# A change to a kernel

A Trainium2 kernel in raw Bass. Each change is traced through the code before it is run; then its result is given, and at the end why.

## The inputs

From the reference program:

~~~python
D_MODEL = 1024
BATCH = 1
SEQ = 256
DEPTH = 2
DEC_BATCH = 1
DEC_SEQ = 256
PAST_LEN = 128
PLE_DIM = 256
N_MIXERS = 2
N_MLA_LAYERS = (DEPTH + 1) // 2
N_GDN_LAYERS = DEPTH // 2
MLA_HEADS = 8
MLA_NOPE_DIM = 128
MLA_ROPE_DIM = 64
MLA_V_DIM = 128
MLA_Q_LORA = 256
MLA_KV_LORA = 128
MLA_IN_DIM = MLA_Q_LORA + MLA_KV_LORA + MLA_ROPE_DIM
ROPE_THETA = 10000.0
Q_BLOCK = 128
GDN_HEADS = 8
GDN_DK = 128
GDN_DV = 128
GDN_CONV = 5
GDN_CHUNK = 64
GDN_QKV_DIM = 2 * GDN_HEADS * GDN_DK + GDN_HEADS * GDN_DV
GDN_IN_DIM = GDN_QKV_DIM + GDN_HEADS * GDN_DV + 4 * GDN_HEADS
N_EXPERTS = 16
D_EXPERT = 1024
EC_CAPACITY_FACTOR = 2
NORM_EPS = 1e-6
kernel_name = 'hybrid_mla_gdn_ec_encoder'
~~~

The reference program's inputs, by name, type and shape:

~~~text
x_prompt: float32 [1, 256, 1024]
x_sample: float32 [1, 256, 1024]
p_prompt: float32 [2, 1, 256, 256]
p_sample: float32 [2, 1, 256, 256]
norm_mix_g: float32 [2, 1024]
norm_ffn_g: float32 [2, 1024]
norm_ple_g: float32 [2, 1024]
final_norm_g: float32 [1024]
mla_w_in: float32 [1, 1024, 448]
mla_q_norm_g: float32 [1, 256]
mla_w_qb: float32 [1, 256, 1536]
mla_kv_norm_g: float32 [1, 128]
mla_w_kvb: float32 [1, 128, 2048]
mla_w_out: float32 [1, 1024, 1024]
gdn_w_in: float32 [1, 1024, 4128]
gdn_conv_w: float32 [1, 5, 3072]
gdn_A_log: float32 [1, 2, 8]
gdn_dt_bias: float32 [1, 2, 8]
gdn_norm_g: float32 [1, 128]
gdn_w_out: float32 [1, 1024, 1024]
moe_w_router: float32 [2, 1024, 16]
moe_w_gate: float32 [2, 16, 1024, 1024]
moe_w_up: float32 [2, 16, 1024, 1024]
moe_w_down: float32 [2, 16, 1024, 1024]
ple_w_proj: float32 [2, 256, 1024]
ple_w_gate: float32 [2, 1024, 1024]
~~~

## The kernel

This version passes the check below. Parts that the changes do not touch are left out, as marked.

~~~python
from contextlib import ExitStack
import numpy as np
import concourse.bass as bass
from concourse import mybir
P = 128
F32 = mybir.dt.float32
U32 = mybir.dt.uint32
ALU = mybir.AluOpType
ACT = mybir.ActivationFunctionType
AX_X = mybir.AxisListType.X
D = 1024
KD = D // P
NS = 2
SEQ = 256
T = NS * SEQ
NJ = T // P
NT = SEQ // P
# ... lines 18 to 21 left out
LAT = QL + KVL + ROPE
SCALE = (NOPE + ROPE) ** -0.5
PLE = 256
NE = 16
FE = 1024
CAP = 2 * SEQ // NE
NSLOT = 8
SLOTW = 4096
HALF = 512
GRP = 4
NQ = NE // GRP
# ... lines 33 to 39 stand in the diff
ROW_MIX, ROW_FFN, ROW_PLE, ROW_QN, ROW_KVN = 0, 16, 32, 48, 50
ROW_GDN = 51
NROWS = 52
GH = 8
CONV = 5
GQKV = 3 * D
# ... lines 46 to 55 left out
class Stage:
    def __init__(self, sem, name, n, readers, before=None):
        self.name, self.n, self.readers = name, n, readers
        self.filled = before.filled if before else sem(name + "_in_psum")
        self.read = before.read if before else {r: sem(f"{name}_read_{r}") for r in dict.fromkeys(readers)}
# ... lines 61 to 71 left out
        before = [x for x in range(i % len(self.readers)) if self.readers[x] == r]
# ... lines 73 to 97 left out
def trunk_kernel(nc, x_prompt, x_sample, p_prompt, p_sample, norm_mix_g, norm_ffn_g, norm_ple_g,
# ... lines 99 to 102 left out
    with ExitStack() as ctx:
        def sb(name, shape, dt=F32):
            return ctx.enter_context(nc.sbuf_tensor(name, shape, dt))
        def sem(name):
            return ctx.enter_context(nc.semaphore(name))
# ... lines 108 to 110 left out
        xn = sb("xn", [P, NJ, D])
        xt = sb("xt", [P, KD, T])
        work = sb("work", [P, D])
        ident = sb("ident", [P, P])
        ones = sb("ones", [P, P])
        diag32 = sb("diag32", [P, 32])
        gains = sb("gains", [P, 64])
        ffn_gains = sb("ffn_gains", [P, 4, 4])
        ss = sb("ss", [P, 32])
        rs = sb("rs", [P, 32])
# ... lines 121 to 126 stand in the diff
        cs = sb("cs", [P, 2, NT, ROPE // 2])
        wr = sb("wr", [P, KD, 2, NE])
        tri = sb("tri", [P, 4, P])
        hid_t = sb("hid_t", [P, 2, 4, P])
        blocks = sb("blocks", [P, 2 * LEVELS, 32], mybir.dt.uint8)
        conv_w = sb("conv_w", [P, CONV * 24])
# ... lines 133 to 136 left out
        psum = ctx.enter_context(nc.psum_tensor("banks", [P, NBANK, HALF], F32))
        def slot(n, k, w):
            return ring[:, n, 0:k * w].rearrange("p (k w) -> p k w", k=k)
# ... lines 140 to 155 left out
        qrr = xt[:, 4:8, :].rearrange("p k t -> p (k t)").rearrange("p (j w) -> p j w", j=NJ)
        ot = xt[:, :, :]
        flat_x = xn[:, :, :].rearrange("p j d -> p (j d)")
        mo_t1, mo_t2 = (flat_x[:, 2048 * a:2048 * a + 2048].rearrange("p (k w) -> p k w", k=4) for a in range(2))
        mo_s1, mo_s2 = (misc[:, 1024 * a:1024 * a + 1024].rearrange("p (k t) -> p k t", k=4) for a in range(2))
        mo_p1, mo_q, mo_w = (misc[:, o:o + 1024].rearrange("p (t w) -> p t w", t=NT) for o in (2816, 3840, 4864))
# ... lines 162 to 168 stand in the diff
        sg, hid = work[:, 0:HALF], work[:, HALF:D]
        aff = fac[:, 0, :, :].rearrange("p j e -> p (j e)").rearrange("p (n s e) -> p n s e", n=NT, s=NS)
# ... lines 171 to 174 left out
        soft = work[:, 640:704].rearrange("p (j e) -> p j e", j=NJ)
        topv = sb("topv", [32, CAP])
# ... lines 177 to 183 stand in the diff
            return ring[:, ple_slot(l, 0), 2048:3072].rearrange("p (j w) -> p j w", j=NJ)
        def ptt(l):
# ... lines 186 to 237 left out
        def stage(name, n, readers, add=True, before=None):
# ... lines 239 to 314 left out
        def piece(kind, n, kh):
            if kind == "down":
                return (6 * n + 8 if n < NE - 1 else NPIECE - 2) + kh
            first = 6 * n - 2 if n else 0
            return first + (2 if kind == "up" else 0) + kh
# ... lines 320 to 328 stand in the diff
        def last_user(r):
            return max(x for x in range(NPIECE) if slot_of(0, x) == place(0, r))
        def nth_load(l, m):
            return sum(slot_of(l, x) == slot_of(l, m) for x in range(m + 1))
        def ple_slot(l, n):
            return place(l, 2 + n)
        PER_LAYER = {"p_t_in_psum": 2, "p_t_read": 2, "pp_in_psum": 8, "pp_read": 8,
                     "gather_in_psum": 4 * NQ, "gather_read_act": 2 * NQ, "gather_read_dve": 2 * NQ,
# ... lines 337 to 342 stand in the diff
        for l in range(2):
# ... lines 344 to 393 left out
            L.s_pg = stage("ple_gate", 14, ["act"] * 2 + ["dve"] * 12, before=L.s_pxt)
# ... lines 395 to 407 stand in the diff
        soft_e, soft_n = sem("router_exp"), sem("router_softmax")
        top_done, onehot_done, gcol_in, gcol_done = sem("top_done"), sem("onehot_done"), sem("gcol_in_psum"), sem("gcol_done")
        gdn_in, alog_in = sem("w_ba_in"), sem("alog_in")
        conv_done, silu_q, sq16 = (sem(x) for x in ("conv_done", "qkv_silu", "head_squares"))
        sums_done, kfac_done, lb_done = sem("sums_done"), sem("k_factors"), sem("beta_log")
        ba_exp, ba_dve, fac_done = sem("ba_exp"), sem("ba_dve"), sem("factors")
        w_comb_done, x_comb_dve, x_comb_pool = sem("weight_sums"), sem("token_sums_dve"), sem("token_sums_pool")
        gm_done, atm_done, m32_done, mc_done, u1_init, t1_done, uf_done, t64_done, zeroed = (
            sem(x) for x in ("gm_done", "masked_decay", "m_blocks_done", "m_compact_done", "u_init", "t_level_done",
                             "u_spread_done", "t64_done", "core_zeroed"))
        mo_weights, mo_tokens, mo_pool, mo_added = (sem(x) for x in ("out_weight_sums", "out_token_sums", "out_added_pool", "out_added"))
        o_sq, o_sum, o_sqrt, gated = sem("o_squares"), sem("o_sums"), sem("o_sqrt"), sem("gated")
        gdn_out1_in = sem("gdn_out1_in")
        fg_in = sem("fg_in")
# ... lines 422 to 428 stand in the diff
        for n, key in enumerate(["w_lat", "w_qb", "w_kvb", "w_mo0", "w_mo1"]):
            take(key, n)
# ... lines 431 to 437 stand in the diff
            use[f"ple_p{l}"] = (loaded[ple_slot(l, 0)], 16 * count[ple_slot(l, 0)])
# ... lines 439 to 442 left out
        expert_w = {"gate": moe_w_gate, "up": moe_w_up, "down": moe_w_down}
# ... lines 444 to 447 left out
        norm_no = {n: i for i, n in enumerate(norms)}
        @block.sync
        def _(sp):
            for j in range(NJ):
                x = (x_prompt, x_sample)[j // NT]
                sp.dma_start(h[:, j, :], x[0, (j % NT) * P:(j % NT + 1) * P, :]).then_inc(x_in[j], 16)
            wl = mla_w_in[0].rearrange("(k p) n -> p k n", p=P)
            sp.dma_start(w_lat[:, 0:4, :], wl[:, 0:4, :]).then_inc(lat_in, 16)
            sp.dma_start(w_lat[:, 4:8, :], wl[:, 4:8, :]).then_inc(loaded[0], 16)
            sp.dma_start(w_qb, mla_w_qb[0].rearrange("(k p) n -> p k n", p=P)).then_inc(loaded[1], 16)
            sp.dma_start(w_kvb, mla_w_kvb[0]).then_inc(loaded[2], 16)
            wo = mla_w_out[0].rearrange("(k p) n -> p k n", p=P)
            for f in range(2):
                sp.dma_start(w_mo[f], wo[:, :, f * HALF:(f + 1) * HALF]).then_inc(loaded[3 + f], 16)
            def load_piece(l, m):
                if m < 4:
                    kind, n = ("gate", "up")[m // 2], 0
                elif m >= NPIECE - 2:
                    kind, n = "down", NE - 1
                else:
                    n = (m - 4) // 6 + 1
                    kind = ("gate", "up", "down")[(m - 4) % 6 // 2]
                    n -= kind == "down"
                kh = m % 2
                slot_n = slot_of(l, m)
# ... lines 473 to 483 stand in the diff
                if l == 1:
                    sp.wait_ge(moe_sem["w_used"], NPIECE)
                    wi = gdn_w_in[0].rearrange("(k p) n -> p k n", p=P)
                    sp.dma_start(wba[:, :, :], wi[:, :, 4 * D:4 * D + 32]).then_inc(gdn_in, 16)
                    for u in range(8):
                        if u >= 2:
                            v = u - 2
                            sp.wait_ge(*(s_qkv.full(part_no(v, P4) + 1) if v < 6 else s_z.full(4 * (v - 5))))
                        sp.dma_start(slot(6 + u % 2, KD, HALF), wi[:, :, u * HALF:(u + 1) * HALF]).then_inc(loaded[6 + u % 2], 16)
                    wo = gdn_w_out[0].rearrange("(k p) n -> p k n", p=P)
                    sp.wait_ge(*core["d"].full(16))
                    sp.dma_start(gw_out[1], wo[:, :, HALF:D]).then_inc(gdn_out1_in, 16)
                    sp.wait_ge(*core["z6"].full(QS))
                    sp.dma_start(gw_out[0], wo[:, :, 0:HALF]).then_inc(loaded[2], 16)
# ... lines 498 to 501 left out
                else:
# ... lines 503 to 519 stand in the diff
                        for s, x in enumerate((p_prompt, p_sample)):
                            sp.dma_start(pin(l)[:, NT * s:NT * s + NT, :],
                                         x[l, 0].rearrange("(j p) d -> p j d", p=P)).then_inc(loaded[n], 16)
                    sp.wait_ge(moe_sem["w_used"], user_before(m) + 1 + L.done["w_used"])
                    load_piece(l, m)
                wg = ple_w_gate[l].rearrange("(k p) n -> p k n", p=P)
                for f in range(2):
                    sp.wait_ge(moe_sem["w_used"], last_user(4 + f) + 1 + L.done["w_used"])
                    n = ple_slot(l, 2 + f)
                    sp.dma_start(slot(n, KD, HALF), wg[:, :, f * HALF:(f + 1) * HALF]).then_inc(loaded[n], 16)
                if l == 1:
                    sp.wait_ge(moe_sem["scat_in_psum"], 8 * NQ + L.done["scat_in_psum"])
                    sp.dma_start(fg, final_norm_g.partition_broadcast(P)).then_inc(fg_in, 16)
            for j in range(NJ):
                y = (y_prompt, y_sample)[j // NT]
                sp.wait_ge(out_ready, j + 1)
                sp.dma_start(y[0, (j % NT) * P:(j % NT + 1) * P, :], xn[:, j, :]).then_inc(out_done, 16)
            sp.wait_ge(out_done, 16 * NJ)
        @block.gpsimd
        def _(pool):
# ... lines 540 to 546 left out
            link(pool.affine_select(out=ident[:, :], in_=ident[:, :], compare_op=ALU.not_equal, fill=1.0,
                                    base=0, pattern=[[-1, P]], channel_multiplier=1))
            pool.sem_inc(ident_done, 1)
            link(pool.memset(diag32[:, :], 0.0))
            for g in range(4):
                link(pool.affine_select(out=diag32[:, :], in_=diag32[:, :], compare_op=ALU.not_equal, fill=1.0,
                                        base=-32 * g, pattern=[[-1, 32]], channel_multiplier=1))
# ... lines 554 to 693 left out
        def added(eng, name, j, f):
            i = norm_no[name]
            prev = norms[i - 1] if i else None
            if prev is None:
                eng.wait_ge(x_in[j], 16)
# ... lines 699 to 705 left out
            elif prev in ("ffn0", "ffn1"):
                eng.wait_ge(moe_sem["scat_free"], 8 * NQ * int(prev[3]) + 8 * (NQ - 1) + 2 * j + f + 1)
            else:
                eng.wait_ge(ple_added, 2 * NJ * int(prev[3]) + PLE_ORDER.index((j, f)) + 1)
        def norm_quarters(act, name, sigmoid):
            n = 4 * NJ * norm_no[name]
            def square(j, f):
                added(act, name, j, f)
                act.activation(work[:, f * HALF:(f + 1) * HALF], h[:, j, f * HALF:(f + 1) * HALF], ACT.Square, scale=1.0 / 32,
                               accum_out=half_ss[:, 2 * j + f:2 * j + f + 1]).then_inc(sq_done, 1)
            def with_eps(j, f, count):
                square(j, f)
                act.wait_ge(sq_done, n + count - 1)
                s = half_ss[:, 2 * j + f:2 * j + f + 1]
# ... lines 720 to 726 stand in the diff
                    act.wait_ge(rstd_done, NJ * norm_no[name] + j + 1)
                    dst, src = half(j, 0, name)
                    act.activation(dst, src, ACT.Copy, scale=rstd[:, j:j + 1]).then_inc(xn_act, 1)
# ... lines 730 to 755 left out
        def norm_act(act, name, j):
            i = norm_no[name]
            f_last = 0 if name in ("ffn0", "mix1", "last") and j >= NT else 1
            for f in (1 - f_last, f_last):
                added(act, name, j, f)
                junk = xn[:, j, f * HALF:(f + 1) * HALF] if name[:3] == "ple" else work[:, f * HALF:(f + 1) * HALF]
                s = half_ss[:, 2 * j + f:2 * j + f + 1]
                act.activation(junk, h[:, j, f * HALF:(f + 1) * HALF], ACT.Square, scale=1.0 / 32, accum_out=s).then_inc(sq_done, 1)
                if f != f_last and name[:3] != "ple":
# ... lines 765 to 771 stand in the diff
                act.activation(dst, src, ACT.Copy, scale=rstd[:, j:j + 1]).then_inc(xn_act, 1)
        def normed(name, j):
            return NJ * (norm_no[name] - 1) + j + 1
# ... lines 775 to 779 left out
        def xt_out(eng, which, st, row, from_=None):
# ... lines 781 to 791 left out
        def _(act):
# ... lines 793 to 815 left out
            for j in range(NJ):
                act.wait_ge(*s_lat.full(j + 1))
                row = psum[:, banks.bank(s_lat, j), 0:LAT]
# ... lines 819 to 836 left out
            for i in range(18):
                if i < 16:
# ... lines 839 to 842 left out
                    for qh in range(2):
                        ins = act.activation(prob[:, i % 2, qh * SEQ:(qh + 1) * SEQ],
                                             psum[:, b, qh * SEQ:(qh + 1) * SEQ], ACT.Exp,
                                             bias=rs[:, 16 + 2 * (i % 2) + qh:17 + 2 * (i % 2) + qh], scale=SCALE,
# ... lines 847 to 1068 left out
            for l in LAYERS:
# ... lines 1070 to 1088 left out
                def gather_out(q):
                    for kp in (0, 2):
                        act.wait_ge(moe_sem["gather_in_psum"], 4 * q + kp + 1 + L.done["gather_in_psum"])
                        for k in (2 * kp, 2 * kp + 1):
                            src = psum[:, 6, (k % 2) * 256:(k % 2 + 1) * 256].rearrange("p (s e c) -> p s e c", s=NS, e=GRP)
                            dst = xg[:, q % 2, k, :, :].rearrange("p e (s c) -> p s e c", s=NS)
                            ins = act.activation(dst, src, ACT.Copy, scale=ffn_gain(8 * l + k))
                        ins.then_inc(moe_sem["gather_read_act"], 1)
                def project_out(part):
                    for i in range(4 * part, 4 * part + 4):
# ... lines 1099 to 1104 stand in the diff
                        act.wait_ge(moe_sem["w_used"], piece("gate", ex, 1) + 1 + L.done["w_used"])
                        if ex:
# ... lines 1107 to 1115 stand in the diff
                            project_out(1)
# ... lines 1117 to 1123 stand in the diff
                        if ex == PPE + 1:
                            project_out(0)
                    elif ex % GRP == 2:
                        gather_out(ex // GRP + 1)
# ... lines 1128 to 1138 left out
        def _(pe):
            def turn_xn(st, name, late=None):
                def turn(k, j):
                    if k % 4 == 0:
                        pe.wait_ge(xn_dve if k >= 4 else xn_act, normed(name, j))
# ... lines 1144 to 1326 left out
            def gdn_pe():
# ... lines 1328 to 1341 left out
                for u in range(6):
# ... lines 1343 to 1354 left out
                    if u == 0:
                        pe.wait_ge(ba_dve, 3)
                        banks.claim(pe, s_cum, 0)
                        for a, masks_ in enumerate(((TRI_LE, TRI_GE), (TRI_GT, TRI_LT))):
                            for d in range(2):
                                c0 = 32 * (2 * a + d)
# ... lines 1361 to 1422 left out
                def build_kk(q, a):
                    d, s, n, j = lane(q, a)
                    i, c0, tok = 4 * q + a, GH + 4 * (q // 2), slice(j * P, (j + 1) * P)
# ... lines 1426 to 1430 left out
                def build_qk(q, a):
                    d, s, n, j = lane(q, a)
                    c0, tok = 4 * (q // 2), slice(j * P, (j + 1) * P)
                    four(build_banks, "qk", 4 * q + a, lambda g: qkv[:, GH + c0 + g, tok], lambda g: qkv[:, c0 + g, tok])
                def level_z(q, v):
# ... lines 1436 to 1440 left out
                    for u in range(16):
                        r0, c0 = 32 * (u % 4), P * (u // 4)
# ... lines 1443 to 1517 left out
                def with_state(name, q, a):
                    d, s, n, j = lane(q, a)
                    i, c0 = 4 * (q // 2) + a, (GH if name == "ks" else 0) + 4 * (q // 2)
# ... lines 1521 to 1659 left out
            for l in LAYERS:
# ... lines 1661 to 1685 left out
                def turn_onehot(q):
                    if q == 0:
                        pe.wait_ge(gcol_done, l + 1)
                    elif q == 1:
                        pe.wait_ge(moe_sem["gather_read_dve"], 4 + L.done["gather_read_dve"])
# ... lines 1691 to 1697 stand in the diff
                    for q in range(NQ):
# ... lines 1699 to 1705 stand in the diff
                    for kp in kps:
                        if q and kp < 2:
                            if q >= 2:
                                pe.wait_ge(moe_sem["scat_free"], 8 * (q - 1) + L.done["scat_free"])
# ... lines 1710 to 1715 left out
                        for k in range(2):
                            for s in range(NS):
# ... lines 1718 to 1745 stand in the diff
                    pe.wait_ge(moe_sem["hid_done"], n + 1 + L.done["hid_done"])
                    if n:
                        pe.wait_ge(moe_sem["hid_t_done"], n + L.done["hid_t_done"])
                    for ft in range(4):
                        mm = pe.transpose(psum[:, 4, ft * P:(ft + 1) * P], hid[:, ft * P:(ft + 1) * P], ident[:, :])
                    mm.then_inc(moe_sem["hid_t_in_psum"], 1)
                def scatter(q):
                    if q == 0:
                        L.s_st.wait_read(pe, 3)
                    if q == NQ - 1:
                        pe.wait_ge(moe_sem["hid_done"], NE + L.done["hid_done"])
                    pe.wait_ge(moe_sem["y_read_act"], GRP * (q + 1) + L.done["y_read_act"])
                    pe.wait_ge(moe_sem["y_read_dve"], GRP * (q + 1) + L.done["y_read_dve"])
                    for g in range(8):
                        j, f = g // 2, g % 2
                        if q == NQ - 1 and g >= 2:
                            if g >= 6:
                                pe.wait_ge(moe_sem["scat_free"], 8 * q + g - 5 + L.done["scat_free"])
                        elif g >= 2:
                            pe.wait_ge(moe_sem["scat_free"], 8 * q + g - 1 + L.done["scat_free"])
# ... lines 1766 to 1770 left out
                        else:
                            pe.wait_ge(moe_sem["scat_free"], 8 * q + L.done["scat_free"])
# ... lines 1773 to 1780 left out
                def turn_p():
                    wait_use(pe, f"ple_p{l}")
                    for k in range(2):
                        who = ("act", "dve")[k]
                        pe.wait_ge(moe_sem["gather_read_" + who], 2 * NQ + L.done["gather_read_" + who])
# ... lines 1786 to 1805 left out
                for ex in range(NE + 1):
                    if ex < NE:
                        q, i = ex // GRP, ex % GRP
                        if i == 0 and q:
                            for who in ("act", "dve"):
                                pe.wait_ge(moe_sem["gather_read_" + who], 2 * (q + 1) + L.done["gather_read_" + who])
                        if ex >= 2:
# ... lines 1813 to 1819 stand in the diff
                        if i == 1 and q:
                            scatter(q - 1)
                        if i == 2 and q + 1 < NQ:
# ... lines 1823 to 1826 left out
                        if ex == PPE + 2:
# ... lines 1828 to 1837 stand in the diff
                            pe.wait_ge(onehot_done, 4 * (l + 1))
                            weigh()
                            for q in range(NQ):
                                turn_onehot(q)
                scatter(NQ - 1)
                turn_xn(L.s_pxt, f"ple{l}", (moe_sem["scat_free"], 8 * NQ * (l + 1)))
# ... lines 1844 to 1864 left out
        def _(dve):
# ... lines 1866 to 1869 left out
                dve.wait_ge(dve_link, n[0])
# ... lines 1871 to 1877 stand in the diff
                                             op0=ALU.mult, op1=ALU.mult).then_inc(out_ready, 1)
                else:
                    dst, src = half(j, 1, name)
                    dve.tensor_scalar(dst, src, rstd[:, j:j + 1], None, ALU.mult).then_inc(xn_dve, 1)
                    if name[:3] == "ple" and j < NJ - 1:
                        dst, src = half(j, 0, name)
                        dve.tensor_scalar(dst, src, rstd[:, j:j + 1], None, ALU.mult).then_inc(xn_act, 1)
# ... lines 1885 to 1892 left out
            xt_out(dve, "dve", s_xt0, ROW_MIX)
# ... lines 1894 to 1900 stand in the diff
                side32 = ring[:, 7, 128:192].rearrange("p (a w) -> p a w", a=2)
# ... lines 1902 to 1904 left out
                link(dve.tensor_single_scalar(row, row, 31, ALU.bitwise_and))
                link(dve.tensor_tensor(dif, row, col, ALU.bitwise_xor))
# ... lines 1907 to 1913 left out
            for j in range(NJ):
                dve.wait_ge(lat_sq, 3 * j + 3)
                dve.reciprocal(rs[:, 4 + 2 * j:6 + 2 * j], rs[:, 4 + 2 * j:6 + 2 * j]).then_inc(lat_rstd, 1)
                dve.wait_ge(lat_rstd, j + 1)
                row = psum[:, banks.bank(s_lat, j), 0:LAT]
                dve.tensor_scalar(lat[:, j, 0:QL], row[:, 0:QL], rs[:, 4 + 2 * j:5 + 2 * j], None, ALU.mult)
                dve.tensor_scalar(lat[:, j, QL:QL + KVL], row[:, QL:QL + KVL], rs[:, 5 + 2 * j:6 + 2 * j], None, ALU.mult).then_inc(lat_norm, 1)
                dve.tensor_scalar(lat[:, j, QL + KVL:LAT], row[:, QL + KVL:LAT], rstd[:, j:j + 1], None, ALU.mult).then_inc(s_lat.freed(j)[0], 1)
# ... lines 1922 to 2043 left out
            def gdn_dve():
# ... lines 2045 to 2340 left out
                for i in range(2 * NJ):
                    j, f = i // 2, i % 2
                    dve.wait_ge(*s_go.full(i + 1))
                    hv = h[:, j, f * HALF:(f + 1) * HALF]
# ... lines 2345 to 2348 left out
            for l in LAYERS:
# ... lines 2350 to 2357 left out
                dve.tensor_tensor(soft, lg, rs[:, 12:16].unsqueeze(2).to_broadcast([P, NJ, NE]), ALU.subtract).then_inc(soft_n, 1)
# ... lines 2359 to 2381 left out
                for t in range(NT):
                    dve.wait_ge(*L.s_ib.full(t + 1))
                    dve.tensor_tensor(rank.rearrange("p (s n) e -> p s n e", s=NS)[:, :, t, :],
                                      picked[:, t, :].rearrange("p (s e) -> p s e", s=NS),
# ... lines 2386 to 2396 stand in the diff
                    for i in range(GRP):
# ... lines 2398 to 2400 left out
                    for q in range(1, NQ, 2):
# ... lines 2402 to 2406 left out
                def gather_out(q):
                    for kp in (1, 3):
                        dve.wait_ge(moe_sem["gather_in_psum"], 4 * q + kp + 1 + L.done["gather_in_psum"])
                        for k in (2 * kp, 2 * kp + 1):
                            src = psum[:, 7, (k % 2) * 256:(k % 2 + 1) * 256].rearrange("p (s e c) -> p s e c", s=NS, e=GRP)
# ... lines 2412 to 2414 left out
                def scatter_add(q):
                    for g in range(8):
# ... lines 2417 to 2423 stand in the diff
                            s = half_ss[:, 2 * j:2 * j + 1]
                            dve.tensor_scalar(s, s, EPS, None, ALU.add).then_inc(sq_done, 1)
# ... lines 2426 to 2428 left out
                for ex in range(NE + 1):
# ... lines 2430 to 2442 left out
                                dve.tensor_copy(ptt(l)[:, k, :], psum[:, 6 + k, :]).then_inc(moe_sem["p_t_read"], 1)
                    if ex:
# ... lines 2445 to 2452 stand in the diff
                dve.wait_ge(moe_sem["scat_free"], 8 * NQ + L.done["scat_free"])
# ... lines 2454 to 2464 left out
                def gated_add(j, f):
                    n = PLE_ORDER.index((j, f)) + 1 + 8 * l
                    dve.wait_ge(ple_sig, n)
                    b, hv = ple_block(j, f), h[:, j, f * HALF:(f + 1) * HALF]
                    link(dve.tensor_tensor(b, b, pp(l)[:, j, f * HALF:(f + 1) * HALF], ALU.mult))
                    dve.tensor_tensor(hv, hv, b, ALU.add).then_inc(ple_added, 1)
                L.s_pxt.wait_read(dve, KD - 1)
                dve.wait_ge(moe_sem["pp_read"], 8 + L.done["pp_read"])
                dve.wait_ge(moe_sem["w_used"], NPIECE * (l + 1))
# ... lines 2474 to 2534 left out
~~~

## The check

Each version is built for the chip and then run in the instruction-level simulator with its race detector on. The run must end, and the outputs must be finite and agree with the reference within bounds. A version can fail by a data race, a semaphore race, a deadlock, NaN or inf, wrong values, a read of memory that it has not written, or a refusal by the build. The simulator fills memory that was never written with NaN and refuses most reads of bytes that still belong to an earlier tile.

## Change 1, to the kernel above

~~~diff
--- before.py
+++ after.py
@@ -33,7 +33,7 @@
 NTOK = NS * CAP
 NPIECE = 6 * NE
 NARROW = 60
-EXTRA = 8
+EXTRA, SECOND, THIRD, AGAIN = 8, 9, 10, 19
 PPE = 10
 LAYERS = range(2)
 NBANK = 8
@@ -121,6 +121,7 @@
         eps = sb("eps", [P, 1])
         half_ss = sb("half_ss", [P, 2 * NJ + 1])
         rstd = sb("rstd", [P, NJ])
+        rms = sb("rms", [P, NJ])
         pick = sb("pick", [P, 4, 32])
         sums = sb("sums", [P, NJ, 16])
         kfac = sb("kfac", [P, 2, NJ, GH])
@@ -162,7 +163,8 @@
         def h_part(s, t, f):
             return h[:, NT * s + t, f * HALF:(f + 1) * HALF]
         rows = misc[0:64, 5632:5760]
-        oh = xt[:, 0:4, :]
+        flat_k = xt[:, :, :].rearrange("p k t -> p (k t)")
+        oh = flat_k[:, 0:2048].rearrange("p (q j c) -> p q j c", q=NQ, j=NJ)
         sc = xt[:, 4:8, :].rearrange("p q (j t) -> p q j t", j=NJ)
         xg = misc[:, 0:4096].rearrange("p (b k e c) -> p b k e c", b=2, k=KD, e=GRP)
         ybuf = misc[:, 4096:6144].rearrange("p (s d) -> p s d", s=NS)
@@ -177,7 +179,9 @@
         ramp = sb("ramp", [P, CAP])
         gcol = sb("gcol", [P, NQ, NS])
         first_down = misc[:, 2048:6144].rearrange("p (k w) -> p k w", k=4)
-        second_down = xt[:, 4:8, :].rearrange("p k t -> p (k t)").rearrange("p (k w) -> p k w", k=2)
+        second_rows = flat_k[:, 1024:4096].rearrange("p (k w) -> p k w", k=3)
+        second_last = (flat_k[:, 512:1024], hid_t[:, 1, :, :].rearrange("p a w -> p (a w)"))
+        third_gate = h[:, :, :]
         def w_proj(l):
             return ring[:, ple_slot(l, 0), 0:2048].rearrange("p (k w) -> p k w", k=2)
         def pin(l):
@@ -320,9 +324,11 @@
         def place(l, r):
             return (6, 7, 0, 1, 2, 5, 3, 4)[r % NSLOT] if l == 0 else (r + 3) % NSLOT
         def slot_of(l, m):
-            if m == EXTRA:
-                return NSLOT
-            n = {EXTRA + 1: 9, EXTRA + 2: 8}.get(m, m - (m > EXTRA))
+            if EXTRA <= m <= THIRD:
+                return NSLOT + m - EXTRA
+            if m == AGAIN:
+                return NSLOT + THIRD - EXTRA
+            n = m + 2 if m < EXTRA else m - 1 if m < AGAIN else m - 2
             return place(l, n if n < NARROW else (4, 5, 6, 7, 0, 1)[(n - NARROW) % 6])
         def user_before(m):
             return max(x for x in range(m) if slot_of(0, x) == slot_of(0, m))
@@ -337,6 +343,8 @@
                      "w_used": NPIECE, "silu_done": NE, "hid_done": NE, "hid_t_in_psum": NE, "hid_t_done": NE,
                      "y_read_act": NE, "y_read_dve": NE, "scat_in_psum": 8 * NQ, "scat_free": 8 * NQ}
         moe_sem = {n: sem(n) for n in PER_LAYER}
+        def down_bank(n):
+            return 4 if n == NE - 1 else 5
         def scatter_bank(q, g):
             return g - 2 if q == NQ - 1 and 2 <= g < 6 else 6 + g % 2
         lay = []
@@ -395,13 +403,15 @@
             banks.skip(2)
         lat_in = sem("w_lat_first_half_loaded")
         vec_in, tab_in, out_done = sem("vec_in"), sem("tab_in"), sem("out_done")
-        x_in = [sem(f"x_in{j}") for j in range(NJ)]
+        x_in = [sem(f"rows_in{j}") for j in range(NJ)]
+        last_in = x_in[:3]
+        def rows_in(l):
+            return 16 * (l + 2)
         consts, ident_done = sem("consts"), sem("ident_done")
         act_link, dve_link, pool_link = sem("act_link"), sem("dve_link"), sem("pool_link")
         sq_done, rstd_done, xn_act, xn_dve = sem("sq_done"), sem("rstd_done"), sem("xn_act"), sem("xn_dve")
         lat_sq, lat_rstd = sem("lat_squares"), sem("lat_rstd")
-        loaded = [sem(f"slot{n}_loaded") for n in range(NSLOT)] + [sem("first_down_loaded")]
-        second_in, last_in = sem("second_down_half_loaded"), sem("last_piece_half_loaded")
+        loaded = [sem(f"slot{n}_loaded") for n in range(NSLOT)] + [sem("first_down_loaded"), sem("second_down_loaded"), sem("third_gate_loaded")]
         ple_added, ple_sig = sem("ple_added"), sem("ple_sigmoid")
         soft_max_done, prob_done, prob_scaled = sem("row_max_done"), sem("prob_done"), sem("prob_scaled")
         lat_norm, rope_k, rope_q = sem("lat_norm"), sem("rope_k"), sem("rope_q")
@@ -422,7 +432,7 @@
         out_ready = sem("out_ready")
         block = ctx.enter_context(nc.Block())
         use = {}
-        count = [0] * (NSLOT + 1)
+        count = [0] * (NSLOT + 3)
         def take(key, n):
             count[n] += 1
             use[key] = (loaded[n], 16 * count[n])
@@ -431,7 +441,7 @@
         for l in range(2):
             lay[l].base = list(count)
             for m in range(NPIECE):
-                count[slot_of(l, m)] += 1
+                count[slot_of(l, m)] += 3 if m == SECOND else 1
             for key, n in ((f"ple_p{l}", 0), (f"ple_g0{l}", 2), (f"ple_g1{l}", 3)):
                 take(key, ple_slot(l, n))
             count[ple_slot(l, 0)] += 2
@@ -473,11 +483,19 @@
                 src = expert_w[kind][l, n].rearrange("(a p k) n -> p a k n", a=2, k=4)
                 if m == EXTRA:
                     sp.dma_start(first_down, src[:, kh, :, :]).then_inc(loaded[slot_n], 16)
-                elif m == EXTRA + 1:
-                    sp.dma_start(slot(slot_n, 4, D)[:, 2:4, :], src[:, kh, 2:4, :]).then_inc(loaded[slot_n], 16)
-                elif m == NPIECE - 1:
-                    sp.dma_start(slot(slot_n, 4, D)[:, 0:2, :], src[:, kh, 0:2, :]).then_inc(last_in, 16)
-                    sp.dma_start(slot(slot_n, 4, D)[:, 2:4, :], src[:, kh, 2:4, :]).then_inc(loaded[slot_n], 16)
+                elif m == SECOND:
+                    sp.dma_start(second_rows, src[:, kh, 0:3, :]).then_inc(loaded[slot_n], 16)
+                    for f in range(2):
+                        sp.dma_start(second_last[f], src[:, kh, 3, f * HALF:(f + 1) * HALF]).then_inc(loaded[slot_n], 16)
+                elif m in (THIRD, AGAIN):
+                    sp.dma_start(third_gate, src[:, kh, :, :]).then_inc(loaded[slot_n], 16)
+                elif m >= NPIECE - 2:
+                    sp.dma_start(slot(slot_n, 4, D)[:, 0:2, :], src[:, kh, 0:2, :]).then_inc(last_in[m - NPIECE + 2], 16)
+                    if m == NPIECE - 1:
+                        sp.dma_start(slot(slot_n, 4, D)[:, 2, :], src[:, kh, 2, :]).then_inc(last_in[2], 16)
+                        sp.dma_start(slot(slot_n, 4, D)[:, 3, :], src[:, kh, 3, :]).then_inc(loaded[slot_n], 16)
+                    else:
+                        sp.dma_start(slot(slot_n, 4, D)[:, 2:4, :], src[:, kh, 2:4, :]).then_inc(loaded[slot_n], 16)
                 else:
                     sp.dma_start(slot(slot_n, 4, D), src[:, kh, :, :]).then_inc(loaded[slot_n], 16)
             for l in LAYERS:
@@ -503,17 +521,19 @@
                     frees = [s_av.freed(15)] * NSLOT
                     frees[5] = (gated, 2 * NJ)
                     frees[2] = s_go.full(8)
-                for m in range(NSLOT):
+                for m in ((0, 1, 2, 3, 6, 7, 4, 5), (1, 2, 3, 4, 6, 7, 0, 5))[l]:
                     sp.wait_ge(*frees[slot_of(l, m)])
                     load_piece(l, m)
                 if l == 0:
                     sp.wait_ge(mo_added, 6)
                 load_piece(l, EXTRA)
+                for s in (xn_act, xn_dve):
+                    sp.wait_ge(s, NJ * norm_no[f"ffn{l}"])
+                load_piece(l, THIRD)
                 sp.wait_ge(*L.s_lg.full(1))
-                src = expert_w["down"][l, 0].rearrange("(a p k) n -> p a k n", a=2, k=4)
-                sp.dma_start(second_down, src[:, 1, 0:2, :]).then_inc(second_in, 16)
-                for m in (EXTRA + 2, EXTRA + 1, *range(EXTRA + 3, NPIECE)):
-                    if m == NARROW + 7:
+                load_piece(l, SECOND)
+                for m in range(THIRD + 1, NPIECE):
+                    if m == NARROW + 8:
                         sp.wait_ge(moe_sem["w_used"], last_user(2) + 1 + L.done["w_used"])
                         n = ple_slot(l, 0)
                         sp.dma_start(w_proj(l), ple_w_proj[l].rearrange("(k p) n -> p k n", p=P)).then_inc(loaded[n], 16)
@@ -720,7 +740,7 @@
                 act.activation(s, s, ACT.Identity, bias=eps[:, :]).then_inc(sq_done, 1)
             def root(j, count):
                 act.wait_ge(sq_done, n + count)
-                act.activation(rstd[:, j:j + 1], half_ss[:, 2 * j:2 * j + 1], ACT.Sqrt,
+                act.activation(rms[:, j:j + 1], half_ss[:, 2 * j:2 * j + 1], ACT.Sqrt,
                                bias=half_ss[:, 2 * j + 1:2 * j + 2]).then_inc(sq_done, 1)
             def scaled(j):
                 if name != "last":
@@ -765,7 +785,7 @@
                     act.wait_ge(sq_done, 4 * (NJ * i + j) + 1)
                     act.activation(s, s, ACT.Identity, bias=eps[:, :]).then_inc(sq_done, 1)
             act.wait_ge(sq_done, 4 * (NJ * i + j) + 3)
-            act.activation(rstd[:, j:j + 1], s, ACT.Sqrt, bias=half_ss[:, 2 * j + 1 - f_last:2 * j + 2 - f_last]).then_inc(sq_done, 1)
+            act.activation(rms[:, j:j + 1], s, ACT.Sqrt, bias=half_ss[:, 2 * j + 1 - f_last:2 * j + 2 - f_last]).then_inc(sq_done, 1)
             if name not in ("mix0", "last") and (name[:3] != "ple" or j == NJ - 1):
                 act.wait_ge(rstd_done, NJ * i + j + 1)
                 dst, src = half(j, 0, name)
@@ -1099,6 +1119,10 @@
                         act.wait_ge(moe_sem["pp_in_psum"], i + 1 + L.done["pp_in_psum"])
                         act.activation(pp(l)[:, i // 2, (i % 2) * HALF:(i % 2 + 1) * HALF], psum[:, 6 + i % 2, :],
                                        ACT.Copy).then_inc(moe_sem["pp_read"], 1)
+                def hidden_in(n):
+                    act.wait_ge(moe_sem["hid_t_in_psum"], n + 1 + L.done["hid_t_in_psum"])
+                    act.activation(hid_t[:, n % 2, :, :], psum[:, 4, :].rearrange("p (k c) -> p k c", k=4),
+                                   ACT.Copy).then_inc(moe_sem["hid_t_done"], 1)
                 gather_out(0)
                 for ex in range(NE + 1):
                     if ex < NE:
@@ -1107,9 +1131,10 @@
                             act.wait_ge(moe_sem["hid_done"], ex + L.done["hid_done"])
                         act.activation(sg, psum[:, 2 * (ex % 2), :], ACT.Silu).then_inc(moe_sem["silu_done"], 1)
                     if ex:
-                        act.wait_ge(moe_sem["hid_t_in_psum"], ex + L.done["hid_t_in_psum"])
-                        act.activation(hid_t[:, (ex - 1) % 2, :, :], psum[:, 4, :].rearrange("p (k c) -> p k c", k=4),
-                                       ACT.Copy).then_inc(moe_sem["hid_t_done"], 1)
+                        if ex < NE:
+                            hidden_in(ex - 1)
+                        if ex == NE - 1:
+                            hidden_in(ex)
                         if ex % GRP == 2 and ex // GRP + 1 < NQ:
                             gather_out(ex // GRP + 1)
                         if ex == PPE + 2:
@@ -1117,7 +1142,7 @@
                         act.wait_ge(moe_sem["w_used"], piece("down", ex - 1, 1) + 1 + L.done["w_used"])
                         i = (ex - 1) % GRP
                         for s in range(NS):
-                            ins = act.activation(ybuf[32 * i:32 * i + 32, s, 0:HALF], psum[32 * s:32 * s + 32, 5, :], ACT.Copy)
+                            ins = act.activation(ybuf[32 * i:32 * i + 32, s, 0:HALF], psum[32 * s:32 * s + 32, down_bank(ex - 1), :], ACT.Copy)
                         ins.then_inc(moe_sem["y_read_act"], 1)
                         if ex == 3:
                             scatter_weights()
@@ -1691,7 +1716,7 @@
                     else:
                         L.s_st.wait_read(pe, q - 2)
                     for j in range(NJ):
-                        mm = pe.transpose(psum[:, 6 + q % 2, j * P:(j + 1) * P], oh[:, j, q * P:(q + 1) * P], ident[:, :])
+                        mm = pe.transpose(psum[:, 6 + q % 2, j * P:(j + 1) * P], oh[:, q, j, :], ident[:, :])
                     mm.then_inc(L.s_st.filled, 1)
                 def weigh():
                     pe.wait_ge(moe_sem["gather_read_act"], 4 + L.done["gather_read_act"])
@@ -1699,7 +1724,7 @@
                         for s in range(NS):
                             c0 = NS * GRP * q + GRP * s
                             for t in range(NT):
-                                mm = pe.matmul(psum[:, 6, c0:c0 + GRP], oh[:, NT * s + t, q * P:(q + 1) * P], aff[:, t, s, GRP * q:GRP * q + GRP],
+                                mm = pe.matmul(psum[:, 6, c0:c0 + GRP], oh[:, q, NT * s + t, :], aff[:, t, s, GRP * q:GRP * q + GRP],
                                                start=(t == 0), stop=(t == NT - 1))
                     mm.then_inc(gcol_in, 1)
                 def gather(q, kps=range(4)):
@@ -1718,28 +1743,31 @@
                                 o = psum[:, 6 + kp % 2, k * 256 + s * P:k * 256 + (s + 1) * P]
                                 c0 = (2 * kp + k) * P
                                 for t in range(NT):
-                                    mm = pe.matmul(o, xn[:, NT * s + t, c0:c0 + P], oh[:, NT * s + t, q * P:(q + 1) * P],
+                                    mm = pe.matmul(o, xn[:, NT * s + t, c0:c0 + P], oh[:, q, NT * s + t, :],
                                                    start=(t == 0), stop=(t == NT - 1))
                         mm.then_inc(moe_sem["gather_in_psum"], 1)
                 def unit_product(kind, n, bank, tokens, ahead={}):
                     for kh in range(2):
                         m = piece(kind, n, kh)
                         r = slot_of(l, m)
-                        w = [first_down if m == EXTRA else slot(r, 4, D)] * 4
-                        if m == EXTRA + 1:
-                            pe.wait_ge(second_in, 16 * (l + 1))
-                            w = [second_down, second_down] + w[2:]
-                        elif m == NPIECE - 1:
-                            pe.wait_ge(last_in, 16 * (l + 1))
+                        if m >= NPIECE - 2:
+                            pe.wait_ge(last_in[m - NPIECE + 2], rows_in(l))
                         else:
-                            pe.wait_ge(loaded[r], 16 * (L.base[r] + nth_load(l, m)))
+                            pe.wait_ge(loaded[r], 16 * (L.base[r] + (3 if m == SECOND else nth_load(l, m))))
+                        def row(k, f):
+                            if m == SECOND and k == 3:
+                                return second_last[f]
+                            w = (first_down, second_rows, third_gate)[r - NSLOT] if r >= NSLOT else slot(r, 4, D)
+                            return w[:, k, f * HALF:(f + 1) * HALF]
                         for k in range(4):
                             if 4 * kh + k in ahead:
                                 ahead[4 * kh + k]()
-                            if k == 2 and m in (EXTRA + 1, NPIECE - 1):
+                            if k == 2 and m == NPIECE - 1:
+                                pe.wait_ge(last_in[2], rows_in(l))
+                            elif k == 2 and m == NPIECE - 2 or k == 3 and m == NPIECE - 1:
                                 pe.wait_ge(loaded[r], 16 * (L.base[r] + nth_load(l, m)))
                             for f in range(2):
-                                mm = pe.matmul(psum[64 * f:64 * f + 64, bank, :], tokens(4 * kh + k), w[k][:, k, f * HALF:(f + 1) * HALF],
+                                mm = pe.matmul(psum[64 * f:64 * f + 64, bank, :], tokens(4 * kh + k), row(k, f),
                                                start=(kh == 0 and k == 0), stop=(kh == 1 and k == 3))
                         mm.then_inc(moe_sem["w_used"], 1)
                 def turn_hidden(n):
@@ -1813,7 +1841,7 @@
                             pe.wait_ge(moe_sem["hid_done"], ex - 1 + L.done["hid_done"])
                         unit_product("gate", ex, 2 * (ex % 2), lambda k: xg[:, q % 2, k, i, :],
                                      {} if ex else {4: rest_of_gather, 6: lambda: gathered(2, "dve")})
-                    if ex:
+                    if 0 < ex < NE:
                         turn_hidden(ex - 1)
                     if ex < NE:
                         unit_product("up", ex, 2 * (ex % 2) + 1, lambda k: xg[:, q % 2, k, i, :])
@@ -1828,10 +1856,12 @@
                             project_p(1)
                     if ex:
                         pe.wait_ge(moe_sem["hid_t_done"], ex + L.done["hid_t_done"])
-                        if ex >= 2:
+                        if 2 <= ex < NE:
                             pe.wait_ge(moe_sem["y_read_act"], ex - 1 + L.done["y_read_act"])
                             pe.wait_ge(moe_sem["y_read_dve"], ex - 1 + L.done["y_read_dve"])
-                        unit_product("down", ex - 1, 5, lambda k: hid_t[:, (ex - 1) % 2, k % 4, 64 * (k // 4):64 * (k // 4) + 64])
+                        unit_product("down", ex - 1, down_bank(ex - 1),
+                                     lambda k: hid_t[:, (ex - 1) % 2, k % 4, 64 * (k // 4):64 * (k // 4) + 64],
+                                     {4: lambda: turn_hidden(NE - 1)} if ex == NE - 1 else {})
                         if ex == PPE + 1:
                             project_p(0)
                         if ex == 3:
@@ -1871,7 +1901,7 @@
             def norm(name, j):
                 i = norm_no[name]
                 dve.wait_ge(sq_done, 4 * NJ * i + (ROOT_AT[j] if name in ("mix1", "last") else 4 * j + 4))
-                dve.reciprocal(rstd[:, j:j + 1], rstd[:, j:j + 1]).then_inc(rstd_done, 1)
+                dve.reciprocal(rstd[:, j:j + 1], rms[:, j:j + 1]).then_inc(rstd_done, 1)
                 dve.wait_ge(rstd_done, NJ * i + j + 1)
                 if name == "last":
                     dve.scalar_tensor_tensor(out=xn[:, j, :], in0=h[:, j, :], scalar=rstd[:, j:j + 1], in1=fg,
@@ -1894,7 +1924,7 @@
             for j in range(NJ):
                 dve.wait_ge(sq_done, 4 * j + 4)
                 dve.tensor_scalar(lat_eps[:, j:j + 1], half_ss[:, 2 * j:2 * j + 1], half_ss[:, 2 * j + 1:2 * j + 2], EPS, ALU.add, ALU.mult)
-                dve.reciprocal(rstd[:, j:j + 1], rstd[:, j:j + 1]).then_inc(rstd_done, 1)
+                dve.reciprocal(rstd[:, j:j + 1], rms[:, j:j + 1]).then_inc(rstd_done, 1)
             def build_masks():
                 dve.wait_ge(consts, 1)
                 row, col, dif, sh = (ring[:, 7, a * 32:(a + 1) * 32].bitcast(mybir.dt.int32) for a in range(4))
@@ -2386,11 +2416,12 @@
                                       psum[:, banks.bank(L.s_ib, t), 0:32].rearrange("p (s e) -> p s e", s=NS),
                                       ALU.mult).then_inc(L.s_ib.freed(t)[0], 1)
                 L.s_ib.wait_read(dve, 1)
-                for q in range(NQ):
-                    dve.tensor_tensor(oh[:, :, q * P:(q + 1) * P].rearrange("p j (e c) -> p j e c", c=CAP),
+                def onehot(q):
+                    dve.tensor_tensor(oh[:, q, :, :].rearrange("p j (e c) -> p j e c", c=CAP),
                                       rank[:, :, GRP * q:GRP * q + GRP].unsqueeze(3).to_broadcast([P, NJ, GRP, CAP]),
                                       ramp[:, :].unsqueeze(1).unsqueeze(1).to_broadcast([P, NJ, GRP, CAP]),
                                       ALU.is_equal).then_inc(onehot_done, 1)
+                onehot(0)
                 def scatter_weights():
                     dve.wait_ge(gcol_in, l + 1)
                     g0 = psum[:, 6, 0:NQ * NS * GRP].rearrange("p (q s e) -> p q s e", q=NQ, s=NS)
@@ -2417,7 +2448,14 @@
                         j, f = g // 2, g % 2
                         dve.wait_ge(moe_sem["scat_in_psum"], 8 * q + g + 1 + L.done["scat_in_psum"])
                         hv = h[:, j, f * HALF:(f + 1) * HALF]
-                        dve.tensor_tensor(hv, hv, psum[:, scatter_bank(q, g), :], ALU.add).then_inc(moe_sem["scat_free"], 1)
+                        if q == 0:
+                            dve.scalar_tensor_tensor(out=hv.rearrange("p (q k) -> p q k", k=4),
+                                                     in0=xn[:, j, f * HALF:(f + 1) * HALF].rearrange("p (k q) -> p q k", k=4),
+                                                     scalar=rms[:, j:j + 1],
+                                                     in1=psum[:, scatter_bank(q, g), :].rearrange("p (q k) -> p q k", k=4),
+                                                     op0=ALU.mult, op1=ALU.add).then_inc(moe_sem["scat_free"], 1)
+                        else:
+                            dve.tensor_tensor(hv, hv, psum[:, scatter_bank(q, g), :], ALU.add).then_inc(moe_sem["scat_free"], 1)
                         if q == NQ - 1 and f == 1:
                             i = NJ * norm_no[f"ple{l}"] + j
                             dve.wait_ge(sq_done, 4 * i + 1)
@@ -2445,8 +2483,11 @@
                         dve.wait_ge(moe_sem["w_used"], piece("down", ex - 1, 1) + 1 + L.done["w_used"])
                         i = (ex - 1) % GRP
                         for s in range(NS):
-                            ins = dve.tensor_copy(ybuf[32 * i:32 * i + 32, s, HALF:D], psum[64 + 32 * s:96 + 32 * s, 5, :])
+                            ins = dve.tensor_copy(ybuf[32 * i:32 * i + 32, s, HALF:D], psum[64 + 32 * s:96 + 32 * s, down_bank(ex - 1), :])
                         ins.then_inc(moe_sem["y_read_dve"], 1)
+                        if ex == 1:
+                            for q in range(1, NQ):
+                                onehot(q)
                         if ex == 3:
                             scatter_weights()
                 scatter_add(NQ - 1)
~~~

### Trace

1. The diff in order.
 - Constants: SECOND=9, THIRD=10, AGAIN=19 join EXTRA=8.
 - New `rms` [P,4] holds the square root. `rstd` holds only its reciprocal.
 - `oh` becomes [q,j,c] in flat xt 0:2048.
 - `second_rows` is flat xt 1024:4096. `second_last` is flat 512:1024 plus `hid_t[:,1]`. `third_gate` is all of `h`.
 - `slot_of` sends 8, 9, 10, 19 to slots 8, 9, 10, 10 and shifts the ring index.
 - `down_bank(15)=4`, otherwise 5.
 - `last_in` reuses `x_in[:3]`. `loaded` and `count` grow to 11.
 - SP's load order, the split of pieces 94 and 95, and the PLE trigger change.
 - Both Sqrt lines and both reciprocals go through `rms`.
 - ACT gets `hidden_in`. PE gets new `oh` indices, per-row waits and an early `turn_hidden(15)`.
 - DVE delays one-hots 1..3 to ex==1. Its scatter for q==0 rebuilds `h` from `xn`.

2. Ring indices. m=0..7 gives n=2..9, so r=2..7,0,1. m=11..18 gives n=10..17, and m=20 gives n=18. The sequence is cyclic without a gap. `user_before(11)`=0, `user_before(18)`=7, `user_before(20)`=11, `user_before(19)`=10. m=61 has n=59 (r=3). m=62 has n=60 (r=4), whose previous user is n=52 (m=54). m=95 has n=93, r=7. No slot is loaded before its user is counted.

3. PLE slot: is r=2 free at m==68? `last_user(2)` is n=58, m=60, so SP waits for 61 uses. m=68 has n=66, the third use of r=4 counted from n=52, and its own wait is 63. Can `turn_p` wait on this load before piece 60 is used? At ex=10 gate is 58,59 and up is 60,61. The code between gate and up is printed and holds no `turn_p`, so it comes after up. No cycle.

4. Counts. SECOND issues three DMAs. `count[...] += 3 if m == SECOND` gives base 0 then 3, and PE waits 16*(base+3): 48, then 96. Slot 10 gets two loads per layer: waits 16, 32, then 48, 64. AGAIN is issued after `w_used` 11, so piece 10 was waited for and used.

5. `last_in` on old semaphores: can the x loads satisfy it? Each `x_in[j]` reaches 16 from the first load. Layer 0 adds 16 and PE waits 32; layer 1 waits 48. The first 16 is waited for by the mix0 norm (`eng.wait_ge(x_in[j], 16)`), which precedes the loads of pieces 94 and 95. PE waits index 1 for rows 0-1, index 2 at k==2, `loaded` at k==3. For m=94 it waits `loaded` at k==2. All match.

6. `h` as weight space. Shape [P,4,1024] equals a piece [P,4,D]. The load waits `xn_act` and `xn_dve` at NJ*norm_no: 4 for ffn0 (norm number 1). The last normed value is NJ*(norm_no-1)+4, the same number. Each xn write follows the squares of its row through `sq_done` and `rstd_done`, so the reads of `h` are over.
 Does the DMA of piece 19 meet the DVE rewrite? Piece 19 is the up product of ex=3. `scatter(0)` is issued at ex=5. The Trainium skill's TensorE page says MATMULs start and complete in program order, so `scat_in_psum` implies piece 19 was read. Closed.

7. Is the residual value right? Weights are read as `(a p k) n`, so column k*128+p of a half of `xn` is element 4p+k of that half. The new operand reads `xn` as `(k q) -> q k`, while `h` and PSUM are viewed `(q k)`. These agree. ffn `xn` carries only `rstd`, since the gain is applied in `gather_out`. `xn * rms` therefore gives back `h` within fp32 rounding. `rms[:, j]` is next written by the ple root, after `added` waits for the last `scat_free` of row j. ple junk goes into a half of `xn` only after that half's wait too. ACT's half of `xn` reaches DVE through PE, which waits `xn_act` before the work ending in `scat_in_psum`.
 Operands: one PSUM input, one SBUF tensor, one SBUF pointer scalar, fp32 SBUF output. The skill's limit of one PSUM tensor input for VectorE is kept.

8. `rms` in place of an in-place root: every printed reciprocal now reads `rms`, and both Sqrt writers write it. In mix0 `lat_eps` reads `half_ss`, untouched. Growth is 16 bytes; two semaphores leave, two arrive.

9. SECOND against xt. The load waits `s_lg.full(1)`. Logit products over all tokens read columns of every k, and the earlier half load over xt[4:8] relied on the same count, so one fill covers all the products. `onehot(0)` is flat 0:512, disjoint from 512:4096. One-hots 1..3 (512:2048) are written after `w_used` reaches `piece("down",0,1)+1` = 10, when piece 9 has been used. `sc` (2048:4096) is filled from ex==3 on. Any other scratch in xt k=1..3 would be in left-out lines.

10. SECOND against `hid_t[:,1]`. Down 0 takes tokens from `hid_t[:,0]` and the last half row from `hid_t[:,1]`. ACT writes slot 1 in `hidden_in(1)`, after `hid_t_in_psum` 2. PE issues that transpose at ex=2, after piece 9. Layer 1's load follows `w_used` ≥ NPIECE, so down 15 of layer 0 is over.

11. Late one-hots: does PE wait for them, and without a cycle? `gather(1)` is at ex=2, after up 2. DVE produces one-hots 1..3 at its ex=1, needing only down 0, issued before. The `onehot_done` wait ahead of `gather` is in left-out lines. A wait for all four at q==0 would lock, but the printed `wait_ge(onehot_done, 4 * (l + 1))` before `weigh` would then be redundant. That suggests a per-q wait.
 Do the inputs survive? `rank` must not lie in `work`, whose columns become `sg` and `hid` at ex=0. Its declaration is left out, so this stays open. `ramp` has its own buffer.

12. Tail. At ex=15 PE does gate 15, `turn_hidden(14)`, up 15, waits y_read 14, then down 14 in bank 5. Before k=4 it runs `turn_hidden(15)`: `hid_done` 16 and `hid_t_done` 15. DVE forms hid 15 before waiting on down 14. ACT does silu 15, `hidden_in(14)`, `hidden_in(15)`, and none of these needs the rest of down 14. No cycle. `hidden_in(15)` writes slot 1 while down 14 reads slot 0; slot 1's last reader is down 13, earlier on PE.
 At ex=16 PE waits `hid_t_done` 16, so ACT has left bank 4 before down 15 writes it. The dropped y_read wait guarded bank 5, which down 15 does not touch. ACT reads partitions 0-63 and DVE 64-127 of bank 4: different quadrants, which the skill's PSUM page says do not collide. `scatter(3)` waits for all 16 y reads and uses banks 0-3, 6, 7.

13. Load order. For l=1, m=0 (slot 5) and m=5 (slot 2) come last, and each waits `frees` by physical slot. For l=0, slots 3 and 4 come last. EXTRA still follows all eight waits. The xn and `s_lg` waits depend on the mixer and router, not on later loads.

14. Weighing. No printed line gives a fault. The riskiest new access is the DMA of expert weights over `h`, closed by the `xn_act`/`xn_dve` waits before it and by PE order through `scat_in_psum` before DVE rewrites it. What remains open is the place of `rank` and the form of the one-hot wait, both in unseen lines. The forecast is a pass.

Verdict before the run: it passes the check (chance of passing: 80 in 100).

### Result

The version passed the check. It also gave the right result on a Trainium2 chip.

## Why change 1 passed

A near version read memory that it had not written, or went out of bounds:

~~~text
RuntimeError: Attempt to read data for sbuf tensor rstd (id: 21) accessed memory that's uninitialized
~~~

From that version to this one:

~~~diff
--- before.py
+++ after.py
@@ -529,5 +529,5 @@
                 load_piece(l, EXTRA)
                 for s in (xn_act, xn_dve):
-                    sp.wait_ge(s, NJ * (norm_no[f"ffn{l}"] + 1))
+                    sp.wait_ge(s, NJ * norm_no[f"ffn{l}"])
                 load_piece(l, THIRD)
                 sp.wait_ge(*L.s_lg.full(1))
@@ -1925,5 +1925,5 @@
                 dve.wait_ge(sq_done, 4 * j + 4)
                 dve.tensor_scalar(lat_eps[:, j:j + 1], half_ss[:, 2 * j:2 * j + 1], half_ss[:, 2 * j + 1:2 * j + 2], EPS, ALU.add, ALU.mult)
-                dve.reciprocal(rstd[:, j:j + 1], rstd[:, j:j + 1]).then_inc(rstd_done, 1)
+                dve.reciprocal(rstd[:, j:j + 1], rms[:, j:j + 1]).then_inc(rstd_done, 1)
             def build_masks():
                 dve.wait_ge(consts, 1)
~~~

The square root moves to `rms`, so every reader of the old in-place root must move too. The easiest one to miss is the mix0 loop, which has its own reciprocal outside `norm`. Both Sqrt activations now write `rms[:, j:j + 1]`. The mix0 loop waits `sq_done` at `4 * j + 4` (two squares, the eps add, the root) and then runs `dve.reciprocal(rstd[:, j:j + 1], rms[:, j:j + 1])`. That is the first write of `rstd`.

The near version kept `rstd` as the source in that loop. ACT had written `rms`, nothing had written `rstd`, and the semaphore was met all the same. The message names exactly that tensor: sbuf tensor `rstd`, uninitialized. It gives no instruction, but this reciprocal is the only differing line that touches `rstd`, and among the printed lines it is the read of `rstd` that runs first. The other hunk only lowers a DMA wait on `xn_act` and `xn_dve` and cannot leave `rstd` unwritten. It removes a second fault that this message does not report: for ffn0 the old wait asked for 8, while by `normed` that norm brings the counts only to 4, so piece 10 would not have been loaded. In the kernel before the change the same line was sound, because Sqrt wrote `rstd` itself.

The rule comes from the message and the stated check: for most reads, the bytes must be written, under that name, before they are read. A semaphore proves that the producer ran, not that it wrote this buffer.

The split also lets the q==0 scatter rebuild `h` as `xn` times `rms` after weights have overwritten `h`.

The trace in hindsight. The forecast was right. Step 8 decided it: both printed Sqrt writers write `rms`, and `rstd` receives its first value from the mix0 reciprocal. One claim there is false. "every printed reciprocal now reads `rms`": only the two that write `rstd` do, while the printed latent-norm reciprocal reads and writes `rs[:, 4 + 2 * j:6 + 2 * j]`.

The other recounted numbers hold. Step 7 took the layout of `xn` from the weight view, since `half` is left out. Step 9 assumed what one `s_lg` fill covers. Step 11 guessed a per-q one-hot wait and left the place of `rank` open, and step 12 placed DVE's `hid` work in left-out lines. The pass settles in the simulator that none of these breaks the run; the chip's result was right as well.

To carry over. When a change splits an in-place value into two buffers, list every writer and reader of the old name, including separate first-use loops, and check that each read names the buffer its producer now writes; the unchanged semaphore wait will not expose a miss.
